# A change to a kernel

A Trainium2 kernel in raw Bass. Each change is traced through the code before it is run; then its result is given, and at the end why.

## The inputs

From the reference program:

~~~python
D_MODEL = 1024
BATCH = 1
SEQ = 512
DEPTH = 1
N_MEM = 256
XATTN_HEADS = 4
XATTN_HEAD_DIM = D_MODEL // XATTN_HEADS
D_FF = 2816
GLA_HEADS = 4
GLA_DK = 64
GLA_DV = 128
GLA_KEY_W = GLA_HEADS * GLA_DK
GLA_VAL_W = GLA_HEADS * GLA_DV
GATE_RANK = 16
GATE_TAU = 16.0
CHUNK = 64
CONV_W = 512
CONV_K = 3
D_MIX = GLA_VAL_W + CONV_W
EPS = 1e-6
IN_SPLITS = (GLA_KEY_W, GLA_KEY_W, GLA_VAL_W, GLA_VAL_W, GATE_RANK, GATE_RANK,
             CONV_W, CONV_W, CONV_W)
D_IN = sum(IN_SPLITS)
DEPTH_2 = 2
Q_BLOCK = 128
ROPE_THETA = 500000.0
ROPE_FRACTION = 4
NORM_EPS = 1e-6
N_MIXERS = 2
DIFF_HEAD_DIM = 64
DIFF_HEADS = D_MODEL // (2 * DIFF_HEAD_DIM)
DIFF_V_DIM = 2 * DIFF_HEAD_DIM
DSA_HEAD_DIM = 64
DSA_HEADS = D_MODEL // DSA_HEAD_DIM
DSA_Q_RANK = D_MODEL // 4
IDX_HEADS = 8
IDX_DIM = 64
TOPK_MAX = 256
D_FF_2 = 4 * D_MODEL
N_DIFF_LAYERS = (DEPTH_2 + 1) // 2
N_DSA_LAYERS = DEPTH_2 // 2
_drawn_inputs = setup_inputs
def setup_inputs(seed=0):
    out = dict(first_inputs(seed))
    for name, value in second_inputs(seed + 1).items():
        if name != "x":
            out[name + "_2"] = value
    return out
def setup_inputs(seed=0):
    import zlib
    import numpy as np
    out = dict(_drawn_inputs(seed))
    spreads = {}
    factors = {'ffn1_norm': 3.234,
     'gla_norm': 5.326,
     'conv_b': 3.649,
     'xattn_norm': 8.0,
     'mem_norm': 6.105,
     'ffn2_norm': 5.36,
     'diff_q_norm_2': 4.326,
     'diff_k_norm_2': 4.337,
     'diff_lam_k1_2': 5.726,
     'diff_subln_2': 3.516,
     'dsa_cq_norm_2': 7.414,
     'dsa_q_norm_2': 8.0,
     'dsa_k_norm_2': 8.0}
    for name, (base, spread) in spreads.items():
        noise = np.random.default_rng([zlib.crc32(name.encode()), seed]).standard_normal(out[name].shape)
        drawn = base * np.exp(spread * noise) if base else spread * noise
        out[name] = __import__('jax').numpy.asarray(drawn.astype(out[name].dtype))
    for name, factor in factors.items():
        out[name] = (out[name] * factor).astype(out[name].dtype)
    return out
~~~

## The kernel

This version passes the check below. Parts that the changes do not touch are left out, as marked.

~~~python
from collections import namedtuple
from contextlib import ExitStack
import numpy as np
import concourse.bass as bass
from concourse import mybir
F32 = mybir.dt.float32
F32R = mybir.dt.float32r
I32 = mybir.dt.int32
ACT = mybir.ActivationFunctionType
ALU = mybir.AluOpType
AX_X = mybir.AxisListType.X
ts, ds = bass.ts, bass.ds
P = 128
S = 512
D = 1024
KT = D // P
ST = S // P
NMEM = 256
MT = NMEM // P
BLK = 16 * P
FF1, FF2 = 2816, 4096
EPS = 1e-6
NEG = -1.0e30
GONE = -3.0e38
# ... lines 25 to 31 stand in the diff
SH, IH, TOPK = 16, 8, 128
ROT = 8
# ... lines 34 to 55 left out
    def __init__(self, name, swiglu, tiles, scale, entry, gain, half=0):
        self.name, self.swiglu, self.tiles, self.scale = name, swiglu, tiles, scale
        self.entry, self.gain, self.half = entry, gain, half
        self.up_blocks = tiles if swiglu else tiles // 2
        self.down_blocks = tiles // 2
# ... lines 61 to 64 left out
MLP = [Pass("mlp", False, FF2 // P // 2, 1.0, 5 + 2 * (i // 2), ("norm_mlp_2", 8 * (i // 2)), i) for i in range(4)]
# ... lines 66 to 70 left out
def plan(stop):
    at, b, tile, upd, down = {}, 0, 0, 1, 0
    stages = [SWIGLU1, ("mix", MIX_BLOCKS), ("x", X_BLOCKS), SWIGLU2, "final", ("diff", DIFF_BLOCKS),
              MLP[0], MLP[1], ("dsa", DSA_BLOCKS), MLP[2], MLP[3]]
    for n, st in enumerate(stages[:stop]):
        if isinstance(st, Pass):
# ... lines 77 to 81 left out
            upd, down = upd + 1, down + KT - 1
# ... lines 83 to 93 left out
def row_banks(diff_b):
    banks, n = [], 0
    for g in range(6):
        for st in range(ST):
# ... lines 98 to 106 left out
def dsa_bank_full(b, group, st):
    last = {G_CQ: b + 2, G_K0: b + 5, G_IQ: b + 4, G_Q1: b + 6, G_K1: b + 8, G_V0: b + 10, G_V1: b + 12}
# ... lines 109 to 123 left out
        self.eng, self.sem, self.n = eng, sem, 0
# ... lines 125 to 127 left out
    def link(self, ins):
        self.done(ins)
        self.eng.wait_ge(self.sem, self.n)
    def wait(self):
        self.eng.wait_ge(self.sem, self.n)
NBUF = 3
def two_blocks(nc, dram, out, stop=11):
    stages, at, nblocks, nupd = plan(stop)
    bank_ends = row_banks(at["diff"][0] if "diff" in at else 0)
    K = 1024
    XT, HH, HL, ARENA, RAW, WHI = 0, 16 * K, 32 * K, 48 * K, 136 * K, 160 * K
    SG, SQ, RSTD, T1, CONST = 184 * K, 192 * K, 196 * K, 198 * K, 202 * K
    ctx = ExitStack()
    with ctx:
        def put(name, shape, offset, dt=F32):
            return nc.alloc_sbuf_tensor_at(name, shape, dt, offset=offset + 2 * K)
        def arena(name, shape, kb, dt=F32):
            return put(name, shape, ARENA + kb * K, dt)
        def sem(name):
            return ctx.enter_context(nc.semaphore(name))
# ... lines 148 to 154 left out
        xT = put("xT", [P, KT, S], XT)
        hh = put("hh", [P, KT, S], HH, F32R)
        hl = put("hl", [P, KT, S], HL, F32R)
        raw = [put(f"raw{i}", [P, BLK], RAW + 8 * K * i) for i in range(NBUF)]
        wlo = [put(f"wlo{i}", [P, BLK], RAW + 8 * K * i, F32R) for i in range(NBUF)]
        whi = [put(f"whi{i}", [P, BLK], WHI + 8 * K * i, F32R) for i in range(NBUF)]
        sg = put("sg", [P, 4, S], SG)
        sq = put("sq", [P, 2, S], SQ)
        rstd = put("rstd", [P, S], RSTD)
        t1 = put("t1", [P, 2, S], T1)
        ident = const("ident", [P, P])
        ones = const("ones", [P, P])
# ... lines 167 to 182 left out
        c_rs = const("c_rs", [P, 4, 32])
        c_w = const("c_w", [P, 4, 32])
        c_u = const("c_u", [P, 32])
# ... lines 186 to 192 left out
        gh = arena("gh", [P, 22, S], 0, F32R)
        gl = arena("gl", [P, 22, S], 44, F32R)
# ... lines 195 to 205 stand in the diff
        m_g = arena("m_g", [P, 2, 2, S], 32)
        m_b = arena("m_b", [P, 2, 2, S], 40)
        m_state = arena("m_state", [P, 2, 2, NCH, GDV], 32)
# ... lines 209 to 217 left out
        m_lo = arena("m_lo", [P, KT, S], 48, F32R)
# ... lines 219 to 225 stand in the diff
        x_kT = arena("x_kT", [P, KT, NMEM], 16)
        x_v = arena("x_v", [P, MT, D], 24)
# ... lines 228 to 260 left out
        c_o = put("c_o", [P, 2, S], SG)
        o_h = arena("o_h", [P, KT, S], 16, F32R)
        o_l = arena("o_l", [P, KT, S], 32, F32R)
# ... lines 264 to 269 stand in the diff
        s_lo = sem("s_lo")
        s_used = sem("s_used")
# ... lines 272 to 275 left out
        s_x = sem("s_x")
        s_mvar = sem("s_mvar")
# ... lines 278 to 281 left out
        s_el = sem("s_el")
# ... lines 283 to 291 left out
        s_gl = sem("s_gl")
# ... lines 293 to 306 stand in the diff
        s_mz = sem("s_mz")
# ... lines 308 to 328 left out
        s_mo = sem("s_mo")
# ... lines 330 to 335 stand in the diff
        s_mfin = sem("s_mfin")
# ... lines 337 to 414 left out
        def width(b):
            d = b - at["dsa"][0] if "dsa" in at else -1
            return {0: 4 * 328, 1: 4 * 328, 3: BLK // 2}.get(d, BLK)
        def transfers(b):
# ... lines 419 to 424 stand in the diff
            return sum(lo_pieces(i) for i in range(b))
# ... lines 426 to 448 left out
        def up_src(w, c0=0):
            v = cols_of(w)
            return lambda i: v[:, :, ds(c0 + i * 256, 256)]
# ... lines 452 to 457 left out
        wdram = {n: dram[n][0] for n in (
# ... lines 459 to 463 left out
        def _(sp):
            def load(b, src):
                if b >= NBUF:
                    sp.wait_ge(s_used, b - NBUF + 1)
                n = int(np.prod(src.shape[1:]))
                dst = raw[b % NBUF][:, 0:n].rearrange("p (k n) -> p k n", n=src.shape[-1])
                sp.dma_start(dst, src).then_inc(s_raw[b % NBUF], 16)
            def load_parts(b, srcs):
                sp.wait_ge(s_used, b - NBUF + 1)
# ... lines 473 to 475 left out
                for src in srcs:
                    sp.dma_start(dst[:, :, c0:c0 + src.shape[-1]], src).then_inc(s_raw[b % NBUF], 16)
# ... lines 478 to 485 left out
            def parameters():
                for name, rows in list(PARAM_ROWS.items())[1:]:
# ... lines 488 to 492 left out
                    sp.dma_start(prow[at0:at0 + rows, :], v).then_inc(s_in, 16)
                sp.dma_start(posi[:, :], dram["positions_2"][0].rearrange("(t p) -> p t", p=P),
                             allow_slow_non_contiguous=True).then_inc(s_in2, 16)
                for name, n in ROWP.items():
                    sp.dma_start(rowp[:, ROWP_AT[name]:ROWP_AT[name] + n],
                                 dram[name][0:1, :].broadcast_to([P, n])).then_inc(s_in2, 16)
                sp.wait_ge(s_vconst, NVC)
# ... lines 500 to 516 stand in the diff
                            load(3, up_src(u)(1))
                            b = stream(4, [up_src(g, 512), up_src(u, 512)], stage.iters - 2)
                        else:
                            b = stream(b, [up_src(g), up_src(u)], stage.iters)
                        down, k0 = wdram[stage.name + "_w_down"], 0
                    else:
                        layer, part = stage.half // 2, stage.half % 2
                        up = dram["mlp_w1_2"][layer]
                        b = stream(b, pairs(up_src(up, part * FF2 // 2)), stage.iters)
                        down, k0 = dram["mlp_w2_2"][layer], part * stage.tiles
# ... lines 527 to 564 left out
                else:
# ... lines 566 to 576 left out
                    wo = wdram["dsa_w_out_2"]
                    for k in range(2):
                        for c0 in (0, 512):
                            load(b, wide_src(wo, c0)(k))
# ... lines 581 to 591 stand in the diff
            nc.gpsimd.memset(ones[:, :], 1.0).then_inc(s_pl, 1)
            nc.gpsimd.memset(carry[:, :], 1.0).then_inc(s_pl, 1)
# ... lines 594 to 610 left out
            nc.gpsimd.memset(carry[:, 0:S:CH], 0.0).then_inc(s_const, 1)
            cut = [0]
# ... lines 613 to 620 stand in the diff
                    cut[0] += 1
            def square_sum(e, b):
                for t in range(1, KT):
# ... lines 624 to 628 left out
                    first = sg[:, 0, :] if t == 1 else sq[:, 0, :]
                    nc.gpsimd.tensor_tensor(sq[:, 0, :], first, sg[:, t % 4, :], ALU.add).then_inc(s_eacc, 1)
            def x_sums(b):
                o, e = b - OUT_BLOCKS, E_X
                def add(t):
# ... lines 634 to 636 left out
                    first = sg[:, 0, :] if t == 1 else sq[:, 0, :]
                    nc.gpsimd.tensor_tensor(sq[:, 0, :], first, sg[:, t % 4, :], ALU.add).then_inc(s_eacc, 1)
# ... lines 639 to 688 left out
            def head_scaled(h):
# ... lines 690 to 695 left out
                nc.gpsimd.tensor_scalar(u, u, 1.5, None, ALU.add).then_inc(s_dny, 1)
# ... lines 697 to 711 left out
            for stage in stages:
# ... lines 713 to 718 left out
                if isinstance(stage, Pass) and stage.half % 2 == 0:
                    split_to(stage.b + 1 if stage.b else 0)
                    square_sum(stage.entry, stage.b)
                elif stage == ("dsa", DSA_BLOCKS):
                    dsa(at["dsa"][0])
            split_to(nblocks - 1)
# ... lines 725 to 731 stand in the diff
                    act.wait_ge(s_raw[i], landed(made[0]))
                    nc.scalar.activation(whi[i][:, 0:width(made[0])], raw[i][:, 0:width(made[0])], ACT.Copy)\
                        .then_inc(s_hi, 1)
                    made[0] += 1
            def prep_part(b, q):
                assert made[0] == b
                i = b % NBUF
                if q == 0:
                    act.wait_ge(s_raw[i], landed(b))
                r = nc.scalar.activation(whi[i][:, ts(q, 512)], raw[i][:, ts(q, 512)], ACT.Copy)
                if q == 3:
                    r.then_inc(s_hi, 1)
                    made[0] += 1
            def copy(dst, src, s, scale=1.0):
                nc.scalar.activation(dst, src, ACT.Copy, scale=scale).then_inc(s, 1)
            def rsqrt(dst, w, s):
                ac.link(nc.scalar.activation(dst, w, ACT.Ln, scale=-2.0))
# ... lines 749 to 756 stand in the diff
                    nc.scalar.activation(hh[:, t, :], xT[:, t, :], ACT.Copy, scale=entry_gain(p, t))\
                        .then_inc(s_eh, 1)
                    if p.entry == E_DIFF:
                        nc.scalar.activation(a_xsq[:, t, :], xT[:, t, :], ACT.Square).then_inc(s_esq, 1)
                    else:
                        if t >= 4:
                            act.wait_ge(s_eacc, acc_at(p.entry) + max(t - 4, 1))
                        nc.scalar.activation(sg[:, t % 4, :], xT[:, t, :], ACT.Square).then_inc(s_esq, 1)
            def ffn(p):
                prep_to(p.b + 1 if p.b else 0)
                if p.half % 2 == 0:
# ... lines 768 to 770 left out
                    act.wait_ge(s_ehalf, p.entry + 1)
# ... lines 772 to 811 left out
            def mix(b, upd):
# ... lines 813 to 827 left out
                half = 0.5 / 16.0
# ... lines 829 to 843 left out
                for n in range(4):
# ... lines 845 to 847 left out
                    nc.scalar.activation(m_r[:, n, :], ps[:, 2 + n, :], ACT.Silu).then_inc(s_mr, 1)
# ... lines 849 to 864 left out
                for h in range(GH):
                    act.wait_ge(s_mo, h + 1)
                    if h >= 2:
# ... lines 868 to 877 stand in the diff
                    nc.scalar.activation(m_hi[:, k, :], src, ACT.Copy).then_inc(s_mhi, 1)
            def xattn(b, upd):
                o = b - OUT_BLOCKS
                at_block = {what: b + n + 1 for n, what in enumerate(X_ORDER)}
                def memory_high(t):
                    act.wait_ge(s_xmT, t // 2 * 2 + 2)
                    nc.scalar.activation(x_mh[:, t, :], ps[:, 6 + t % 4 // 2, ts(t % 2, NMEM)], ACT.Copy,
                                         scale=col("mem_norm", t)).then_inc(s_xmh, 1)
                def x_tile(t):
                    act.wait_ge(s_x, 8 * (upd - 1) + t + 1)
# ... lines 888 to 891 left out
                    nc.scalar.activation(sg[:, t % 4, :], xT[:, t, :], ACT.Square).then_inc(s_esq, 1)
# ... lines 893 to 963 left out
            def row_bank(k, dst, sqr=True):
                act.wait_ge(*row_bank_ready(k))
                scale = dr[:, 4 + k % 4:5 + k % 4]
# ... lines 967 to 1015 left out
                def squares(h):
                    act.wait_ge(s_dor, h + 1)
                    if h:
                        act.wait_ge(s_doss, h)
                    nc.scalar.activation(d_osq[:, :], d_o[:, h % 2, :], ACT.Square).then_inc(s_dosq, 1)
# ... lines 1021 to 1173 left out
            def row_rstd2(g):
                act.wait_ge(s_rvar, 7 + g)
                rsqrt(c_rs[:, g, :], c_w[:, g, :], s_rrs2)
            for stage in stages:
                if isinstance(stage, Pass):
# ... lines 1179 to 1187 stand in the diff
                nc.tensor.matmul(dst, w_hi, x_hi, start=start, stop=False)
                nc.tensor.matmul(dst, w_hi, x_lo, start=False, stop=False)
# ... lines 1190 to 1200 stand in the diff
                        pe.wait_ge(*ready(k))
                    for j in range(2):
                        c = slice(k * 256 + j * P, k * 256 + (j + 1) * P)
                        r = mm3(ps[:, banks[j], 0:n], whi[w][:, c], wlo[w][:, c], xh[:, k, 0:n], xl[:, k, 0:n],
                                k == 0, k == KT - 1)
                r.then_inc(s_used, 1)
            def down_part(p, d, banks, last):
# ... lines 1208 to 1213 stand in the diff
                    if last and n < KT - 1:
                        r.then_inc(s_down, 1)
                return r
            def down(p):
                b = p.b + p.up_blocks
# ... lines 1219 to 1227 left out
                for d in range(2, p.down_blocks):
                    use(b + d)
                    down_part(p, d, range(KT), d == p.down_blocks - 1).then_inc(s_used, 1)
            def square_total(p):
# ... lines 1232 to 1242 stand in the diff
                        pe.wait_ge(s_sg, before + 2)
# ... lines 1244 to 1250 stand in the diff
                        pe.wait_ge(s_gl, before + p.step)
                    if r == 1 and p.half % 2 == 0:
                        pe.wait_ge(s_ehalf, p.entry + 1)
# ... lines 1254 to 1260 stand in the diff
                            .then_inc(s_tr0, 1)
                down(p)
            def out_part(b, j, ready, xh, xl, k0=0, k1=KT, order=range(KT)):
                use(b + j)
                w = (b + j) % NBUF
                for i in range(k0, k1):
                    k = order[i]
                    if j == 0:
                        pe.wait_ge(ready[0], ready[1] + i)
                    for n in range(2):
# ... lines 1271 to 1273 left out
                        if i == KT - 1:
                            r.then_inc((s_down, s_used)[n], 1)
            pe.wait_ge(s_const, 1)
            pe.wait_ge(s_in0, 16)
            nc.tensor.transpose(ps[:, 7, 0:8], prow0[:, :], ident[0:8, 0:8]).then_inc(s_tr0, 1)
# ... lines 1279 to 1286 left out
            def mix(b, upd):
                x0, wz, wq = 8 * (upd - 1), b % NBUF, (b + 1) % NBUF
# ... lines 1289 to 1306 left out
                def gates():
# ... lines 1308 to 1313 left out
                def turn_keys():
# ... lines 1315 to 1322 left out
                def chunk_sums(d):
                    pe.wait_ge(s_mktc, 4)
                    if d:
                        pe.wait_ge(s_mst, 14)
                    for j in range(2):
                        for n in range(NCH):
                            rows = slice(CH * (n % 2), CH * (n % 2) + CH)
                            for h in range(2):
                                r = nc.tensor.matmul(
                                    ps[CH * h:CH * h + CH, (0, 1, 6, 7)[2 * j + n % 2], ts(n // 2, GDV)],
                                    m_kst_row[rows, d, j, n // 2, CH * h:CH * h + CH],
                                    m_v[rows, n // 2, ts(2 * j + h, GDV)], start=True, stop=True)
                        r.then_inc(s_mds, 1)
                def products(h):
# ... lines 1337 to 1340 left out
                    rows = slice(CH * (h % 2), CH * (h % 2) + CH)
                    for d in range(2):
                        for st in range(ST):
                            r = nc.tensor.matmul(ps[:, (0, 1, 6, 7)[2 * (h % 2) + d], ts(st, P)],
# ... lines 1345 to 1357 stand in the diff
                    r.then_inc(s_used, 1)
                pe.wait_ge(s_mqk, 2)
                up_block(b + 5, (2, 3), hh, hl, S)
# ... lines 1361 to 1370 stand in the diff
                up_block(b + 9, (2, 3), hh, hl, S)
# ... lines 1372 to 1374 left out
                up_block(b + 10, (4, 5), hh, hl, S)
# ... lines 1376 to 1384 stand in the diff
                                         start=st == 0, stop=False, skip_group_check=True)
                    for d in range(2):
                        for n in (range(1, NCH), range(NCH - 1))[d]:
                            r = nc.tensor.matmul(ps[:, bank, ts(n, CH)], m_state[rows, d, h // 2, n, :],
# ... lines 1389 to 1401 stand in the diff
                            c = t % 2 * NMEM + m * P
                            r = nc.tensor.transpose(ps[:, 6 + t % 4 // 2, c:c + P], x_mrow[:, m, ts(t, P)],
                                                    ident[:, :])
                        r.then_inc(s_xmT, 1)
                out_part(b + MIX_BLOCKS, 0, (s_mfin, 1), m_hi, m_lo, order=MIX_OUT)
# ... lines 1407 to 1414 left out
            def xattn(b, upd):
                x0 = 8 * (upd - 1)
# ... lines 1417 to 1555 left out
                def squares(st, k):
                    row, part = divmod(4 * st + k, 2)
                    for t in range(4 * part, 4 * part + 4):
                        r = nc.tensor.matmul(ps[:, 7, 2 * row:2 * row + 2], a_xsq[:, t, ts(row, P)], gsq[:, t, :],
                                             start=t == 0, stop=t == KT - 1)
                    if row == ST - 1 and part:
                        r.then_inc(s_ess, 1)
# ... lines 1563 to 1697 left out
            def dsa(b, upd):
# ... lines 1699 to 1813 left out
                def scores(p):
# ... lines 1815 to 1817 left out
                    for a in range(2):
                        rows = slice(64 * a, 64 * a + 64)
# ... lines 1820 to 1884 left out
                for p in range(32):
# ... lines 1886 to 1894 left out
                    f, part = divmod(p - 2, 4)
# ... lines 1896 to 1902 left out
                pe.wait_ge(s_x, 8 * upd + 8)
# ... lines 1904 to 1907 left out
                for n in range(4):
                    out_tile(b + 14, n, (7,), n).then_inc(s_used if n == 3 else s_down, 1)
# ... lines 1910 to 1912 left out
                use(b + 15)
                for n in range(4, 8):
                    out_tile(b + 15, n, range(4, 8), n).then_inc(s_used if n == 7 else s_down, 1)
            for stage in stages:
                if isinstance(stage, Pass):
# ... lines 1918 to 1930 stand in the diff
            dv = Chain(dve, s_dv)
            def split_lo(dst, src, hi, s):
                V.tensor_tensor(dst, src, hi.bitcast(F32), ALU.subtract).then_inc(s, 1)
            def half(w, ss, n, s):
                V.tensor_scalar(w, ss, -0.5 / n, -0.5 * EPS, ALU.mult, ALU.add).then_inc(s, 1)
            def refine(y, w, u):
                dv.link(V.tensor_tensor(u, y, y, ALU.mult))
                dv.link(V.tensor_tensor(w, w, u, ALU.mult))
                dv.link(V.scalar_tensor_tensor(out=y, in0=w, scalar=1.5, in1=y, op0=ALU.add, op1=ALU.mult))
            def update_tile(n, down, b_last, out, scale=1.0):
                if out in ("diff", "dsa"):
                    dve.wait_ge(*((s_used, b_last + n // 4) if n % 4 == 3 else (s_down, down + n - n // 4 + 1)))
                elif out:
                    dve.wait_ge(*((s_used, b_last - 3 + n // 2 + 1) if n % 2 else (s_down, down + n // 2 + 1)))
                else:
# ... lines 1946 to 1951 stand in the diff
            def entry(p, tile):
                def lo(t):
                    dve.wait_ge(s_eh, 8 * p.entry + t + 1)
                    V.scalar_tensor_tensor(out=hl[:, t, :], in0=xT[:, t, :], scalar=entry_gain(p, t),
                                           in1=hh[:, t, :].bitcast(F32), op0=ALU.mult, op1=ALU.subtract)\
                        .then_inc(s_el, 1)
# ... lines 1958 to 1962 left out
            def entry_factor(p):
                dve.wait_ge(s_ess, p.entry + 1)
                half(t1[:, 0, :], ps[:, 7, :], D, s_ehalf)
                dve.wait_ge(s_erstd, p.entry + 1)
                refine(rstd[:, :], t1[:, 0, :], t1[:, 1, :])
            def ffn(p):
                for r in range(p.iters):
                    bank, k0 = 4 * (r % 2), p.step * r
                    if p.swiglu:
# ... lines 1972 to 1984 left out
                        for n in range(2):
                            dve.wait_ge(s_gh, p.tile + k0 + n + 1)
# ... lines 1987 to 1992 stand in the diff
                                                       in1=rstd[:, :], op0=ALU.max, op1=ALU.mult).then_inc(s_v, 1)
                            for n in range(2 * j, 2 * j + 2):
                                dve.wait_ge(s_gh, p.tile + k0 + n + 1)
                                split_lo(gl[:, k0 + n, :], ps[:, bank + n, :], gh[:, k0 + n, :], s_gl)
# ... lines 1997 to 2038 left out
            def mix(b, upd, tile):
# ... lines 2040 to 2130 left out
                def masked(h):
# ... lines 2132 to 2140 left out
                    V.tensor_tensor(m_att[:, h, :], m_att[:, h, :], t1[:, 0, :], ALU.add).then_inc(s_matc, 1)
# ... lines 2142 to 2148 left out
                def convolved(t):
                    w = [col("conv_w", 4 * i + t) for i in range(3)]
                    c, u = m_conv[:, t, :], m_u[:, t, :]
                    dve.wait_ge(s_mu, t + 1)
                    dv.link(V.tensor_scalar(c, u, w[1], col("conv_b", t), ALU.mult, ALU.add))
                    dv.link(V.scalar_tensor_tensor(out=c[:, 1:S], in0=u[:, 0:S - 1], scalar=w[0], in1=c[:, 1:S],
                                                   op0=ALU.mult, op1=ALU.add))
                    V.scalar_tensor_tensor(out=c[:, 0:S - 1], in0=u[:, 1:S], scalar=w[2], in1=c[:, 0:S - 1],
                                           op0=ALU.mult, op1=ALU.add).then_inc(s_mconv, 1)
# ... lines 2158 to 2161 left out
                convolved(1)
                masked(2)
                masked(3)
                gated(1)
# ... lines 2166 to 2181 stand in the diff
                    src = m_r[:, k, :] if k < GH else m_u[:, k - GH, :]
                    split_lo(m_lo[:, k, :], src, m_hi[:, k, :], s_mfin)
# ... lines 2184 to 2192 stand in the diff
                        dve.wait_ge(s_mcr, t + 1)
                        V.tensor_tensor(m_u[:, t, :], m_conv[:, t, :], ps[:, 2 + t, :], ALU.mult).then_inc(s_mn, 1)
# ... lines 2195 to 2197 left out
            def xattn(b, upd, tile):
                def low(t):
                    dve.wait_ge(s_eh, 8 * E_X + t + 1)
                    V.scalar_tensor_tensor(out=hl[:, t, :], in0=xT[:, t, :], scalar=col("xattn_norm", t),
                                           in1=hh[:, t, :].bitcast(F32), op0=ALU.mult, op1=ALU.subtract)\
                        .then_inc(s_el, 1)
# ... lines 2204 to 2234 left out
                def max_(h):
                    dve.wait_ge(s_xs, h + 1)
                    bank = 6 - 2 * (h % 2)
                    banks = ps[:, bank:bank + 2, :].rearrange("p b (q m) -> p (b q) m", m=NMEM)
# ... lines 2239 to 2523 left out
            for stage in stages:
                if isinstance(stage, Pass):
# ... lines 2526 to 2534 left out
                    last, p = stage.b + stage.up_blocks + stage.down_blocks - 1, stage
# ... lines 2536 to 2547 left out
                b, upd, dn = at[name]
                if name in ("mix", "x"):
                    {"mix": mix, "x": xattn}[name](b, upd, tile)
                else:
# ... lines 2552 to 2562 stand in the diff
    from concourse.bass_utils import run_bass_kernel_spmd
    nc = bacc.Bacc("TRN2", target_bir_lowering=False, num_devices=1, dynamic_dma_scratch_size=1024)
    arrays, dram = {}, {}
    for name in inputs:
        a = np.ascontiguousarray(inputs[name])
        arrays["in_" + name] = a
        dram[name] = nc.dram_tensor("in_" + name, a.shape, mybir.dt.from_np(a.dtype), kind="ExternalInput").ap()
# ... lines 2570 to 2572 left out
~~~

## The check

Each version is built for the chip and then run in the instruction-level simulator with its race detector on. The run must end, and the outputs must be finite and agree with the reference within bounds. A version can fail by a data race, a semaphore race, a deadlock, NaN or inf, wrong values, a read of memory that it has not written, or a refusal by the build. The simulator fills memory that was never written with NaN and refuses most reads of bytes that still belong to an earlier tile.

## Change 1, to the kernel above

~~~diff
--- before.py
+++ after.py
@@ -25,7 +25,7 @@
 LN_SET, SILU_SET = "natural_log_exp_and_others", "silu_and_others"
 SIGMOID_SET = "sigmoid_and_others"
 GH, GDK, GDV, CH = 4, 64, 128, 64
-MIX_OUT = (4, 5, 0, 1, 2, 3, 6, 7)
+MIX_OUT = (4, 5, 6, 7, 0, 1, 2, 3)
 NCH = S // CH
 Q0, K0, V0, R0, Z0, BG0, CG0, XV0 = 0, 256, 512, 1024, 1536, 1568, 2080, 2592
 ZW = 32
@@ -195,11 +195,12 @@
         xrows = arena("xrows", [P, ST, D], 0)
         prow = arena("prow", [NPARAM - 8, P], 16)
         prow0 = arena("prow0", [8, P], 17)
-        orows = arena("orows", [P, ST, D], 0)
+        res012 = arena("res012", [P, ST - 1, D], 32)
+        res3 = arena("res3", [P, 1, D], 76)
         m_qT = arena("m_qT", [P, 2, S], 0)
         m_kT = arena("m_kT", [P, 2, S], 4)
         m_kst_row = arena("m_kst_row", [P, 2, 2, ST, P], 0)
-        m_half = arena("m_half", [P, 4, S], 72)
+        m_diag = arena("m_diag", [P, 4, S], 72)
         m_v = arena("m_v", [P, ST, S], 8)
         m_r = arena("m_r", [P, 4, S], 16)
         m_u = arena("m_u", [P, 4, S], 24)
@@ -219,7 +220,6 @@
         m_z = put("m_z", [P, S], SG)
         m_dech = put("m_dech", [P, 2, 2, NCH], SG + 2 * K)
         m_dec = put("m_dec", [P, 2, 2, NCH], SG + 3 * K)
-        m_rstd = put("m_rstd", [P, 4, S], SG)
         x_mrow = arena("x_mrow", [P, MT, D], 80)
         x_mh = arena("x_mh", [P, KT, NMEM], 0, F32R)
         x_ml = arena("x_ml", [P, KT, NMEM], 8, F32R)
@@ -264,6 +264,8 @@
         ps = ctx.enter_context(nc.psum_tensor("ps", [P, 8, S], F32))
         s_in = sem("s_in")
         s_in0 = sem("s_in0")
+        s_rawa = sem("s_rawa")
+        s_hi0 = sem("s_hi0")
         s_xin = [sem("s_xin0"), sem("s_xin1")]
         s_raw = [sem("s_raw0"), sem("s_raw1"), sem("s_raw2")]
         s_hi = sem("s_hi")
@@ -293,14 +295,14 @@
         s_down = sem("s_down")
         s_ac = sem("s_ac")
         s_dv = sem("s_dv")
-        s_ot = sem("s_ot")
+        s_resT = sem("s_resT")
+        s_res = sem("s_res")
         s_orow = sem("s_orow")
         s_out = sem("s_out")
         s_lam = sem("s_lam")
         s_lam2 = sem("s_lam2")
         s_in2 = sem("s_in2")
         s_pl = sem("s_pl")
-        s_orow_v = sem("s_orow_v")
         s_memrow = sem("s_memrow")
         s_ang = sem("s_ang")
         s_rope = sem("s_rope")
@@ -330,6 +332,9 @@
         s_mosq = sem("s_mosq")
         s_mss = sem("s_mss")
         s_mrstd = sem("s_mrstd")
+        s_mny = sem("s_mny")
+        s_mdiag = sem("s_mdiag")
+        s_mrow = sem("s_mrow")
         s_mu = sem("s_mu")
         s_mn = sem("s_mn")
         s_mhi = sem("s_mhi")
@@ -419,6 +424,8 @@
             return 2 if "dsa" in at and b - at["dsa"][0] in (0, 1) else 1
         def landed(b):
             return 16 * sum(transfers(i) for i in range(b % NBUF, b + 1, NBUF))
+        def res_half(n):
+            return (res012[:, n // 2, :] if n < 6 else res3[:, 0, :])[:, ts(n % 2, 512)]
         def lo_pieces(b):
             return (width(b) + 511) // 512
         def lo_before(b):
@@ -500,17 +507,19 @@
                 sp.dma_start(gate_w[0:16, 0, :], dram["gate_fwd_w"][0]).then_inc(s_in2, 16)
                 sp.dma_start(gate_w[16:32, 1, :], dram["gate_bwd_w"][0]).then_inc(s_in2, 16)
             sp.dma_start(prow0[:, :], dram["ffn1_norm"].rearrange("a (r c) -> (a r) c", c=P)).then_inc(s_in0, 16)
+            first = up_src(wdram["ffn1_w_gate"])(0)
             for h in range(2):
                 sp.dma_start(xrows[:, :, ts(h, 512)],
                              dram["x"][0].rearrange("(t p) d -> p t d", p=P)[:, :, ts(h, 512)])\
                     .then_inc(s_xin[h], 16)
+                sp.dma_start(raw[0][:, ts(h, 1024)].rearrange("p (k n) -> p k n", n=256), first[:, 4 * h:4 * h + 4, :])\
+                    .then_inc((s_rawa, s_raw[0])[h], 16)
             b = 0
             for stage in stages:
                 if isinstance(stage, Pass):
                     if stage.swiglu:
                         g, u = wdram[stage.name + "_w_gate"], wdram[stage.name + "_w_up"]
                         if b == 0:
-                            load(0, up_src(g)(0))
                             load(1, up_src(u)(0))
                             load(2, up_src(g)(1))
                             parameters()
@@ -581,11 +590,10 @@
                             b += 1
             assert b == nblocks
             o_v = out[0].rearrange("(t p) d -> p t d", p=P)
-            for st in range(ST):
-                sp.wait_ge(s_orow, st + 1)
-                sp.wait_ge(s_orow_v, st + 1)
-                sp.dma_start(o_v[:, st, :], orows[:, st, :]).then_inc(s_out, 16)
-            sp.wait_ge(s_out, 16 * ST)
+            for n in range(2 * ST):
+                sp.wait_ge(s_orow, n + 1)
+                sp.dma_start(o_v[:, n // 2, ts(n % 2, 512)], res_half(n)).then_inc(s_out, 16)
+            sp.wait_ge(s_out, 16 * 2 * ST)
         @block.gpsimd
         def _(pool):
             nc.gpsimd.memset(ident[:, :], 0.0).then_inc(s_pl, 1)
@@ -613,8 +621,11 @@
             def split_to(b):
                 while cut[0] <= min(b, nblocks - 1):
                     i = cut[0] % NBUF
-                    pool.wait_ge(s_hi, cut[0] + 1)
+                    if cut[0]:
+                        pool.wait_ge(s_hi, cut[0])
                     for q in range(lo_pieces(cut[0])):
+                        if cut[0] == 0:
+                            pool.wait_ge(s_hi0, q + 1)
                         c = slice(512 * q, min(512 * q + 512, width(cut[0])))
                         nc.gpsimd.tensor_tensor(wlo[i][:, c], raw[i][:, c], whi[i][:, c].bitcast(F32),
                                                 ALU.subtract).then_inc(s_lo, 1)
@@ -725,7 +736,11 @@
         @block.scalar
         def _(act):
             ac = Chain(act, s_ac)
-            made = [0]
+            made = [1]
+            def first_block(h):
+                act.wait_ge((s_rawa, s_raw[0])[h], 16)
+                for q in (2 * h, 2 * h + 1):
+                    nc.scalar.activation(whi[0][:, ts(q, 512)], raw[0][:, ts(q, 512)], ACT.Copy).then_inc(s_hi0, 1)
             def prep_to(b):
                 while made[0] <= min(b, nblocks - 1):
                     i = made[0] % NBUF
@@ -749,8 +764,10 @@
                 nc.scalar.activation(dst, dst, ACT.Exp, scale=-0.5).then_inc(s, 1)
             def entry(p):
                 for t in range(KT):
-                    if t == 4:
-                        prep_to(p.b + 1)
+                    if t in (2, 4) and p.b == 0:
+                        first_block(t // 2 - 1)
+                    if t == 5 and p.b == 0:
+                        prep_to(1)
                     act.wait_ge(s_x, 8 * (p.upd - 1) + t + 1)
                     if t == 0 and p.b:
                         act.wait_ge(s_used, p.free)
@@ -868,10 +885,15 @@
                         act.wait_ge(s_mss, h - 1)
                     nc.scalar.activation(sq[:, h % 2, :], m_o[:, h, :], ACT.Square).then_inc(s_mosq, 1)
                 prep_to(b + 13)
+                act.wait_ge(s_mvar, 1)
+                rsqrt(c_rs[:, 0, 0:16], c_w[:, 0, 0:16], s_mrstd)
+                prep_to(b + 14)
+                act.wait_ge(s_mny, 1)
                 for h in range(GH):
-                    act.wait_ge(s_mvar, h + 1)
-                    rsqrt(m_rstd[:, h, :], m_half[:, h, :], s_mrstd)
-                prep_to(b + 14)
+                    for st in range(ST):
+                        r = nc.scalar.activation(m_diag[:, h, ts(st, P)], ident[:, :], ACT.Copy,
+                                                 scale=c_rs[:, 0, 4 * h + st:4 * h + st + 1])
+                    r.then_inc(s_mdiag, 1)
                 for i, k in enumerate(MIX_OUT):
                     act.wait_ge(s_mn, i + 1)
                     src = m_r[:, k, :] if k < GH else m_u[:, k - GH, :]
@@ -1179,9 +1201,6 @@
                     ffn(stage)
                 elif stage != "final":
                     {"mix": mix, "x": xattn, "diff": diff, "dsa": dsa}[stage[0]](*at[stage[0]][:2])
-            for k in range(1, 2 * ST, 2):
-                act.wait_ge(s_ot, k + 1)
-                copy(orows[:, k // 2, ts(k % 2, 512)], ps[:, k, :], s_orow)
         @block.tensor
         def _(pe):
             def mm3(dst, w_hi, w_lo, x_hi, x_lo, start, stop):
@@ -1190,11 +1209,11 @@
                 return nc.tensor.matmul(dst, w_lo, x_hi, start=False, stop=stop)
             def use(b, q=None):
                 pe.wait_ge(s_lo, lo_before(b) + (lo_pieces(b) if q is None else q + 1))
-            def up_block(b, banks, xh, xl, n, ready=None, between=None, at=4):
+            def up_block(b, banks, xh, xl, n, ready=None, between=None):
                 w = b % NBUF
                 for k in range(KT):
-                    if between is not None and k == at:
-                        between()
+                    if between is not None and k in between:
+                        between[k]()
                     if k % 2 == 0:
                         use(b, k // 2)
                     if ready is not None:
@@ -1208,6 +1227,11 @@
                 w = (p.b + p.up_blocks + d) % NBUF
                 for n in banks:
                     for k in range(2):
+                        if p is MLP[3]:
+                            c, rows = slice(k * D + n % 2 * S, k * D + n % 2 * S + S), ts(n // 2, P)
+                            r = mm3(ps[:, n, :], gh[:, 2 * d + k, rows], gl[:, 2 * d + k, rows], whi[w][:, c],
+                                    wlo[w][:, c], d == 0 and k == 0, last and k == 1)
+                            continue
                         c = slice(k * D + n * P, k * D + (n + 1) * P)
                         r = mm3(ps[:, n, :], whi[w][:, c], wlo[w][:, c], gh[:, 2 * d + k, :], gl[:, 2 * d + k, :],
                                 d == 0 and k == 0, last and k == 1)
@@ -1232,11 +1256,23 @@
                 pe.wait_ge(s_eacc, acc_at(p.entry) + 7)
                 pe.wait_ge(s_x, 8 * (p.upd - 1) + 8)
                 nc.tensor.matmul(ps[:, 7, :], ones[:, :], sq[:, 0, :], start=True, stop=True).then_inc(s_ess, 1)
+            def turn_residual(x0, part):
+                pe.wait_ge(s_x, x0 + 8)
+                if part:
+                    pe.wait_ge(s_res, 4)
+                for n in range(4 * part, 4 * part + 4):
+                    for t in range(4):
+                        r = nc.tensor.transpose(ps[:, 4 + n % 4, ts(t, P)], xT[:, 4 * (n % 2) + t, ts(n // 2, P)],
+                                                ident[:, :])
+                    r.then_inc(s_resT, 1)
             def ffn(p):
                 x0 = 8 * (p.upd - 1)
                 for r in range(p.iters):
                     bank, before = 4 * (r % 2), p.tile + p.step * (r - 2)
                     head = p.half % 2 == 0 and r == 0
+                    last_first = p is MLP[3] and r == 0
+                    if p is MLP[3] and r == 1:
+                        pe.wait_ge(s_res, 8)
                     if r < 2:
                         pe.wait_ge(s_x, x0 + bank + 2)
                     elif p.swiglu:
@@ -1244,7 +1280,8 @@
                     else:
                         pe.wait_ge(s_gl, before + 2)
                     up_block(p.b + 2 * r, (bank, bank + 1), hh, hl, S,
-                             (lambda k: (s_el, 8 * p.entry + k + 1)) if head else None)
+                             (lambda k: (s_el, 8 * p.entry + k + 1)) if head else None,
+                             between={4: lambda: turn_residual(x0, 0)} if last_first else None)
                     if r < 2:
                         pe.wait_ge(s_x, x0 + bank + 4)
                     else:
@@ -1254,7 +1291,8 @@
                         if p is SWIGLU1:
                             pe.wait_ge(s_par, 2)
                     up_block(p.b + 2 * r + 1, (bank + 2, bank + 3), hh, hl, S,
-                             between=(lambda: square_total(p)) if head else None, at=3 if p.b else 6)
+                             between={3 if p.b else 6: lambda: square_total(p)} if head else
+                             {3: lambda: turn_residual(x0, 1)} if last_first else None)
                     if p is SWIGLU1 and r == 0:
                         pe.wait_ge(s_in, 16 * (len(PARAM_ROWS) - 1))
                         nc.tensor.transpose(ps[:, 6, 0:NPARAM - 8], prow[:, :], ident[0:NPARAM - 8, 0:NPARAM - 8])\
@@ -1345,13 +1383,14 @@
                                                  m_kin[rows, d, h // 2, ts(st, P)],
                                                  m_qin[rows, d, h // 2, ts(st, P)], start=True, stop=True)
                     r.then_inc(s_matt, 1)
-                up_block(b + 2, (4, 5), hh, hl, S, between=gates)
+                up_block(b + 2, (4, 5), hh, hl, S, between={4: gates})
                 pe.wait_ge(s_mzg, 4)
                 for j in range(2):
-                    use(b + 3 + j)
                     w = (b + 3 + j) % NBUF
                     for st in range(ST):
                         for k in range(4):
+                            if st == 0:
+                                use(b + 3 + j, k)
                             kk = 4 * j + k
                             r = mm3(ps[:, (0, 1, 6, 7)[st], :], hh[:, kk, ts(st, P)], hl[:, kk, ts(st, P)],
                                     whi[w][:, ts(k, S)], wlo[w][:, ts(k, S)], kk == 0, kk == KT - 1)
@@ -1361,10 +1400,10 @@
                 pe.wait_ge(s_mqk, 4)
                 up_block(b + 6, (4, 5), hh, hl, S)
                 pe.wait_ge(s_mr, 2)
-                up_block(b + 7, (2, 3), hh, hl, S, between=turn_keys)
+                up_block(b + 7, (2, 3), hh, hl, S, between={4: turn_keys})
                 chunk_sums(0)
                 pe.wait_ge(s_mr, 4)
-                up_block(b + 8, (4, 5), hh, hl, S, between=lambda: chunk_sums(1))
+                up_block(b + 8, (4, 5), hh, hl, S, between={4: lambda: chunk_sums(1)})
                 products(0)
                 products(1)
                 pe.wait_ge(s_mc, 2)
@@ -1376,9 +1415,12 @@
                 pe.wait_ge(s_matc, 4)
                 def squares(h):
                     pe.wait_ge(s_mosq, h + 1)
-                    nc.tensor.matmul(ps[:, (0, 1, 6, 7)[h], :], ones[:, :], sq[:, h % 2, :],
-                                     start=True, stop=True).then_inc(s_mss, 1)
-                for h in range(GH):
+                    for st in range(ST):
+                        c = 2 * (4 * h + st)
+                        r = nc.tensor.matmul(ps[:, 0, c:c + 2], sq[:, h % 2, ts(st, P)], ones[:, 0:2],
+                                             start=True, stop=True)
+                    r.then_inc(s_mss, 1)
+                def head_out(h):
                     bank, rows = (0, 1, 6, 7)[h], slice(CH * (h % 2), CH * (h % 2) + CH)
                     for st in range(ST):
                         nc.tensor.matmul(ps[:, bank, ts(st, P)], m_v[:, st, ts(h, GDV)], m_att[:, h, ts(st, P)],
@@ -1389,13 +1431,18 @@
                                                  m_qin[rows, d, h // 2, ts(n, CH)], start=False,
                                                  stop=d == 1, skip_group_check=True)
                     r.then_inc(s_mot, 1)
-                    if h:
-                        squares(h - 1)
-                squares(3)
+                def both(f, h, g, i):
+                    return lambda: (f(h), g(i))
                 pe.wait_ge(s_mu, 2)
-                up_block(b + 11, (2, 3), hh, hl, S)
+                up_block(b + 11, (2, 3), hh, hl, S, between={0: lambda: head_out(0), 2: lambda: head_out(1),
+                                                             4: both(head_out, 2, squares, 0),
+                                                             6: both(head_out, 3, squares, 1)})
                 pe.wait_ge(s_mu, 4)
-                up_block(b + 12, (4, 5), hh, hl, S)
+                up_block(b + 12, (4, 5), hh, hl, S, between={1: lambda: squares(2), 2: lambda: squares(3)})
+                for h in range(GH):
+                    pe.wait_ge(s_mdiag, h + 1)
+                    nc.tensor.matmul(ps[:, (0, 1, 6, 7)[h], :], ones[:, :], m_diag[:, h, :], start=True, stop=True)\
+                        .then_inc(s_mrow, 1)
                 def turn_memory(t0):
                     for t in range(t0, t0 + 4):
                         for m in range(MT):
@@ -1918,13 +1965,6 @@
                     ffn(stage)
                 elif stage != "final":
                     {"mix": mix, "x": xattn, "diff": diff, "dsa": dsa}[stage[0]](*at[stage[0]][:2])
-            for st in range(ST):
-                for half in range(2):
-                    for t in range(4):
-                        pe.wait_ge(s_x, 8 * (nupd - 1) + 4 * half + t + 1)
-                        r = nc.tensor.transpose(ps[:, 2 * st + half, ts(t, P)], xT[:, 4 * half + t, ts(st, P)],
-                                                ident[:, :])
-                    r.then_inc(s_ot, 1)
         @block.vector
         def _(dve):
             V = nc.vector
@@ -1946,6 +1986,10 @@
                     dve.wait_ge(*((s_used, b_last + 1) if n == KT - 1 else (s_down, down + n + 1)))
                 V.scalar_tensor_tensor(out=xT[:, n, :], in0=ps[:, n, :], scalar=scale, in1=xT[:, n, :],
                                        op0=ALU.mult, op1=ALU.add).then_inc(s_x, 1)
+            def residual(part):
+                for n in range(4 * part, 4 * part + 4):
+                    dve.wait_ge(s_resT, n + 1)
+                    V.tensor_copy(res_half(n), ps[:, 4 + n % 4, :]).then_inc(s_res, 1)
             def first_tile(n):
                 dve.wait_ge(s_tr0, n + 2)
                 V.tensor_copy(xT[:, n, :], ps[:, n, :]).then_inc(s_x, 1)
@@ -1987,6 +2031,8 @@
                             split_lo(gl[:, k0 + n, :], ps[:, bank + 2 + n, :], gh[:, k0 + n, :], s_gl)
                     else:
                         for j in range(2):
+                            if p is MLP[3] and r == 0:
+                                residual(j)
                             dve.wait_ge(s_used, p.b + 2 * r + j + 1)
                             for n in range(2 * j, 2 * j + 2):
                                 V.scalar_tensor_tensor(out=ps[:, bank + n, :], in0=ps[:, bank + n, :], scalar=0.0,
@@ -2166,16 +2212,20 @@
                 for h in range(GH):
                     dve.wait_ge(s_mot, h + 1)
                     V.tensor_copy(m_o[:, h, :], ps[:, (0, 1, 6, 7)[h], :]).then_inc(s_mo, 1)
-                convolved(2)
-                convolved(3)
+                    if h < 2:
+                        convolved(2 + h)
                 dve.wait_ge(s_mr, 4)
                 for h in range(GH):
                     dve.wait_ge(s_mo, h + 1)
                     dv.done(V.scalar_tensor_tensor(out=m_r[:, h, :], in0=m_o[:, h, :], scalar=col("gla_norm", h),
                                                    in1=m_r[:, h, :], op0=ALU.mult, op1=ALU.mult))
-                for h in range(GH):
-                    dve.wait_ge(s_mss, h + 1)
-                    half(m_half[:, h, :], ps[:, (0, 1, 6, 7)[h], :], GDV, s_mvar)
+                y, w, u = c_rs[:, 0, 0:16], c_w[:, 0, 0:16], c_u[:, 0:16]
+                dve.wait_ge(s_mss, GH)
+                half(w, ps[:, 0, 0:32:2], GDV, s_mvar)
+                dve.wait_ge(s_mrstd, 1)
+                dv.link(V.tensor_tensor(u, y, y, ALU.mult))
+                dv.link(V.tensor_tensor(w, w, u, ALU.mult))
+                V.scalar_tensor_tensor(out=y, in0=w, scalar=1.5, in1=y, op0=ALU.add, op1=ALU.mult).then_inc(s_mny, 1)
                 def lo(i):
                     k = MIX_OUT[i]
                     dve.wait_ge(s_mhi, i + 1)
@@ -2184,9 +2234,9 @@
                 dv.wait()
                 for i, k in enumerate(MIX_OUT):
                     if k < GH:
-                        dve.wait_ge(s_mrstd, k + 1)
-                        refine(m_rstd[:, k, :], m_half[:, k, :], t1[:, k % 2, :])
-                        V.tensor_tensor(m_r[:, k, :], m_r[:, k, :], m_rstd[:, k, :], ALU.mult).then_inc(s_mn, 1)
+                        dve.wait_ge(s_mrow, k + 1)
+                        V.tensor_tensor(m_r[:, k, :], m_r[:, k, :], ps[:, (0, 1, 6, 7)[k], :], ALU.mult)\
+                            .then_inc(s_mn, 1)
                     else:
                         t = k - GH
                         dve.wait_ge(s_used, b + 11 + t // 2 + 1)
@@ -2552,11 +2602,12 @@
                     {"diff": diff, "dsa": dsa}[name](b, upd, dn)
                 last = b + blocks + OUT_BLOCKS - 1
                 tile = lambda n, dn=dn, last=last, name=name: update_tile(n, dn, last, name)
-            for n in range(KT):
-                tile(n)
-            for k in range(0, 2 * ST, 2):
-                dve.wait_ge(s_ot, k + 1)
-                V.tensor_copy(orows[:, k // 2, 0:512], ps[:, k, :]).then_inc(s_orow_v, 1)
+            last = MLP[3].b + MLP[3].up_blocks + MLP[3].down_blocks
+            for n in range(2 * ST):
+                dve.wait_ge(*((s_used, last) if n == KT - 1 else (s_down, MLP[3].down + n + 1)))
+                dve.wait_ge(s_res, n + 1)
+                V.scalar_tensor_tensor(out=res_half(n), in0=ps[:, n, :], scalar=1.0, in1=res_half(n), op0=ALU.mult,
+                                       op1=ALU.add).then_inc(s_orow, 1)
 _OUT = "out_0_dram"
 def kernel(**inputs):
     import concourse.bacc as bacc
~~~

### Trace

1. The diff, hunk by hunk.
- `MIX_OUT` becomes (4,5,6,7,0,1,2,3).
- Arena: `orows` goes, `res012` is at 32 KiB (12 KiB) and `res3` at 76 KiB (4 KiB). `m_half` becomes `m_diag`, same bytes. `m_rstd` goes.
- Semaphores: s_rawa, s_hi0, s_resT, s_res, s_mny, s_mdiag and s_mrow are new; s_ot and s_orow_v go.
- SP: block 0 loads in two halves, and the output leaves in eight half rows.
- Pool: block 0 is split against s_hi0, the others against s_hi one lower.
- ACT: `first_block`; mix takes one small rsqrt on `c_rs`, then diagonals; the final row copies go.
- PE: `between` becomes a dict; MLP[3]'s down pass is token-major; `turn_residual` uses banks 4-7; heads interleave with b+11 and b+12; squares go to bank 0; diagonal matmuls go to banks 0,1,6,7.
- DVE: residual copies; convolutions interleave with head copies; head products read PSUM; the final add goes into `res_half`.

2. Block 0. Does the count stay consistent? Halves 0 and 1 of raw[0] raise s_rawa and s_raw[0] by 16 each; `first_block(0)` waits for s_rawa, `first_block(1)` for s_raw[0]. Four pieces raise s_hi0 to 4, and Pool waits for `q + 1`. `landed(3)` is still 32. With `made = [1]`, block 1 raises s_hi to 1 and Pool waits for `cut[0]` = 1. At t=4 `first_block(1)` precedes the `s_eacc` wait, so Pool's split before `square_sum` cannot block it. Closed.

3. Residual. MLP[3] has 16 tiles: gh covers 0-32 KiB and gl 44-76 KiB, so 32-44 and 76-80 KiB are free of both. `turn_residual(x0, 0)` waits for s_x of all eight tiles, so banks 4-7 have been drained and xT is final. It writes four banks; DVE copies them and s_res reaches 4; part 1 waits for 4 and reuses the banks. At r=1, `pe.wait_ge(s_res, 8)` comes before banks 4,5 are written. DVE calls `residual(0)` before it waits for the first block and `residual(1)` before the second, the same sequence as PE's. No cycle.

4. Final pass. Bank n holds token rows `ts(n // 2, P)` and columns of half n%2; stationary gh and moving whi are `[128,128]` and `[128,512]`. `res_half(n)` has the same row and half. The final DVE wait takes s_down for n=0..6 and s_used for n=7, in the order `down_part` raises them. SP waits for s_orow n+1 and needs 16*8 at the end. This agrees.

5. Squares in mix. `squares(h)` writes `ps[:, 0, c:c + 2]` with c from 0 to 30, after s_mosq h+1. Does it overlap the DVE copy of head 0 out of bank 0? The Square waits for s_mo h+1, which follows that copy. Each matmul is a complete group, so a cleared bit costs no sum. sq slot h%2 is refilled only after `act.wait_ge(s_mss, h - 1)`. DVE reads columns 0,2,...,30 after s_mss 4, sixteen values in the order 4h+st. Closed.

6. The rsqrt. DVE writes c_w and raises s_mvar; ACT writes c_rs and raises s_mrstd; DVE refines and raises s_mny; ACT then scales ident. Each handover has a semaphore. The diagonal holds token rstd, and ones^T times it repeats the row in all partitions, which is the wanted factor. The PE result goes to banks (0,1,6,7)[h] after s_mdiag, hence after DVE's reading of bank 0. Closed so far.

7. Head interleaving. `head_out(0)` runs at k=0 before `use(b + 11, 0)`, but `head_out(1)` comes after it. ACT's head loop needs s_mo 4 before its visible `prep_to(b + 13)`. Whether block b+11 was already converted depends on an earlier prep in the lines left out between 849 and 864; nothing is concluded from that.

8. Who reads the row factors, and until when? DVE: `dve.wait_ge(s_mrow, k + 1)`, then `V.tensor_tensor(m_r[:, k, :], m_r[:, k, :], ps[:, (0, 1, 6, 7)[k], :], ALU.mult)`. With the new order, i=0..3 are the convolution tiles 4..7 and the heads are i=4..7. So bank 0 is read at i=4 and bank 1 at i=5.

9. What writes banks 0 and 1 next? After the diagonal matmuls PE reaches `out_part(b + MIX_BLOCKS, 0, (s_mfin, 1), m_hi, m_lo, order=MIX_OUT)`. Its only waits before the first matmul are `use(b + 13)` and `pe.wait_ge(ready[0], ready[1] + i)`, which is s_mfin >= 1 at i=0. The matmul's destination line, 1271 to 1273, is left out. `update_tile` fixes it, though: tile n reads `ps[:, n, :]`, even n after s_down n//2+1, odd n after s_used of block `b_last - 3 + n // 2`. The block with j=0 therefore fills tiles 0 and 1, that is banks 0 and 1.

10. Does s_mfin >= 1 imply that DVE has read bank 0? s_mfin is raised by `lo(i)` after s_mhi i+1; ACT converts tile i after s_mn i+1. `lo(0)` needs only the first convolution product. Its call is in the three left-out lines after the loop body. Per-tile counts on both sides (`s_mn, i + 1`, `s_mhi, i + 1`, `ready[1] + i`) and a separate `def lo(i)` fit a call inside the loop, one trip behind, with a last call after it. Then s_mfin is 1 once trip i=1 is done, three trips before bank 0 is read. A placement wholly after the loop would make it safe, and the printed lines do not exclude that outright.

11. In the earlier version the same start was harmless: DVE read banks 0,1,6,7 in `half` before any tile product, and the refined factors lay in SBUF. Now the factor for heads 0 and 1 is in the bank that `out_part` starts. PE's later waits, i=1..7, come after the i=0 write and protect nothing. The Trainium skill's PSUM page says that a TensorE write and a VectorE read on one bank and quadrant must be kept apart by semaphores, and the hardware does not arbitrate.

12. Weighing. Blocks 0, the residual and the final add close. A possible stall in step 7 hangs on unseen lines. The strongest fault is banks 0 and 1: PE's first output matmul of mix is ordered only after the first finished convolution tile, while DVE's reads of the row factors come at i=4 and i=5. The overwrite would also spoil values, but the race detector meets the unordered pair during the mix stage, before any output comparison. The forecast is a data race in PSUM.

Verdict before the run: it fails with a data race (chance of passing: 17 in 100).

### Result

The version failed with a data race.

~~~text
PsumBankConflict: PSUM bank conflict (core 0): DVE READ(ps) and the earlier PE WRITE(ps) both use PSUM bank 0, partitions 0-31, and nothing orders them: the earlier instruction is PE instruction #2431 and engine DVE is only synchronized with PE instructions through #2425.
Prior Instruction I-6805 :  PE Matmult out=[dt.float32@ps_set:[[4096, 128], [1, 512]]] in=[dt.float32r@m_hi_118_set+2048:[[4096, 128], [1, 512]], dt.float32r@wlo1_56_set+1024:[[2048, 128], [1, 128]]] start_tensor_calc=False stop_tensor_calc=False tile_size=(128, 128) tile_position=(0, 0) 
Current Instruction I-16615 : DVE TensorTensor wait:S[s_mrow]>=1 out=[dt.float32@m_r_105_set:[[2048, 128], [1, 512]]] in=[dt.float32@m_r_105_set:[[2048, 128], [1, 512]], dt.float32@ps_set:[[4096, 128], [1, 512]]] op=AluOpType.mult  update:S[s_mn]++1
~~~

## Trying a fix

Steps 8 to 10 found it: PE #2431 reads `m_hi` at +2048, tile 4, so i=0 of `out_part`, and fills bank 0 before DVE's `s_mrow` >= 1 product. Heads 0 and 1 need banks outside 0 and 1: banks 2 and 3, once `s_mn` reaches 2.

~~~diff
--- before.py
+++ after.py
@@ -1440,7 +1440,8 @@
                 pe.wait_ge(s_mu, 4)
                 up_block(b + 12, (4, 5), hh, hl, S, between={1: lambda: squares(2), 2: lambda: squares(3)})
+                pe.wait_ge(s_mn, 2)
                 for h in range(GH):
                     pe.wait_ge(s_mdiag, h + 1)
-                    nc.tensor.matmul(ps[:, (0, 1, 6, 7)[h], :], ones[:, :], m_diag[:, h, :], start=True, stop=True)\
+                    nc.tensor.matmul(ps[:, (2, 3, 6, 7)[h], :], ones[:, :], m_diag[:, h, :], start=True, stop=True)\
                         .then_inc(s_mrow, 1)
                 def turn_memory(t0):
@@ -2236,5 +2237,5 @@
                     if k < GH:
                         dve.wait_ge(s_mrow, k + 1)
-                        V.tensor_tensor(m_r[:, k, :], m_r[:, k, :], ps[:, (0, 1, 6, 7)[k], :], ALU.mult)\
+                        V.tensor_tensor(m_r[:, k, :], m_r[:, k, :], ps[:, (2, 3, 6, 7)[k], :], ALU.mult)\
                             .then_inc(s_mn, 1)
                     else:
~~~

Convolution tiles 0 and 1 release banks 2 and 3 at `s_mn` 2, before any head needs `s_mrow`, so the wait closes no visible cycle. The first output block then meets no pending reader in banks 0 and 1, and it ends only after `s_mfin` 8, so later output blocks find every factor read. The risk left is a fault in the residual or final pass, which the stopped run never reached. Chance of passing: 71 in 100.

The patched version passed the check.

The pass shows that no conflict on banks 0 and 1 is left (the message named bank 0 only), in the simulator only, since the patched version was not run on a chip. The patch cures the fault and keeps the tile order. It orders slightly more than the banks need: `pe.wait_ge(s_mn, 2)` stands before the loop, so head 0 also waits for the second convolution product, which only bank 3 needs, and heads 2 and 3, whose banks 6 and 7 need neither product, wait too. That the new wait closes no cycle also rested on left-out lines, since the instruction that raises `s_mcr`, for which each convolution product waits, is not printed; the patched run ended, so the check meets no cycle there.

## Why change 1 failed

The rule is in the message and on the Trainium skill's PSUM page: two engines on one bank and quadrant need a semaphore between them. The version before the change was protected because `half` read these banks before the loop and `refine` kept the factors in SBUF. A chip could be harmed (not run): the factor can be overwritten before DVE reads it, or the accesses can collide.

The trace in hindsight. Steps 8 to 10 decided it, and they hold. Step 10 rested on left-out lines for where `lo(i)` is called and said so; the result settles it against a placement wholly after the loop. Step 9 derived the destination banks from `update_tile`, with the matmul's own line left out; the message confirms bank 0.

Step 7's possible stall over block b+11 stands on lines that the patch leaves alone. The patched version ran to the end in the simulator, so the check meets no stall there.

To carry over. When an intermediate moves from SBUF into a PSUM bank, or the consuming order changes, find the next writer of that bank and check that the waits before its first write there, taken together, imply the last read of that bank, not just the first trip of the reading loop.
